# A change to a kernel

A Trainium2 kernel in raw Bass. Each change is traced through the code before it is run; then its result is given, and at the end why.

## The inputs

From the reference program:

~~~python
D_MODEL = 1024
BATCH = 1
SEQ = 256
DEPTH = 1
DEC_BATCH = 8
DEC_SEQ = 16
PAST_LEN = 512
CHUNK = 64
Q_BLOCK = 128
TOK_BLOCK = 128
EPS = 1e-6
H_A = 8
KVH_A = 2
GRP_A = H_A // KVH_A
DH_A = 64
H_IDX = 8
D_IDX = 64
TOPK_MAX = 256
H_B = 4
DK_B = 64
DV_B = 128
ROT_BASE = 10000.0
W_A = H_A * DH_A
W_B = H_B * DV_B
D_MIX = W_A + W_B
SPLIT_SIZES = (H_A * DH_A, KVH_A * DH_A, KVH_A * DH_A, H_IDX * D_IDX, D_IDX, H_IDX,
               H_B * DK_B, H_B * DK_B, H_B * DV_B, W_B)
D_IN = H_A * DH_A + 2 * KVH_A * DH_A + H_IDX * D_IDX + D_IDX + H_IDX + 2 * H_B * DK_B + H_B * DV_B + W_B
N_KEYS = 128
N_EXPERTS = N_KEYS * N_KEYS
PEER_HEADS = 8
PEER_TOPK = 16
D_PKEY = 256
D_PHALF = D_PKEY // 2
kernel_name = 'hybrid_dsa_retention_peer_stream_step'
_drawn_inputs = setup_inputs
def setup_inputs(seed: int = 0) -> dict:
    key = jax.random.key(seed)
    ks = jax.random.split(key, 16)
    def nrm(k, shape, s):
        return jax.random.normal(k, shape, jnp.float32) * s
    return {
        'x_prompt': nrm(ks[0], (BATCH, SEQ, D_MODEL), 1.0),
        'x_sample': nrm(ks[1], (DEC_BATCH, DEC_SEQ, D_MODEL), 1.0),
        'cache_attn_k': nrm(ks[2], (DEPTH, DEC_BATCH, PAST_LEN, KVH_A, DH_A), 1.0),
        'cache_attn_v': nrm(ks[3], (DEPTH, DEC_BATCH, PAST_LEN, KVH_A, DH_A), 1.0),
        'cache_idx_k': nrm(ks[4], (DEPTH, DEC_BATCH, PAST_LEN, D_IDX), 1.0),
        'state_retention': nrm(ks[5], (DEPTH, DEC_BATCH, H_B, DK_B, DV_B), 0.5),
        'ln1_g': 1.0 + nrm(ks[6], (DEPTH, D_MODEL), 0.02),
        'w_in': nrm(ks[7], (DEPTH, D_MODEL, D_IN), D_MODEL ** -0.5),
        'w_out': nrm(ks[8], (DEPTH, D_MIX, D_MODEL), D_MIX ** -0.5),
        'ln2_g': 1.0 + nrm(ks[9], (DEPTH, D_MODEL), 0.02),
        'peer_w_query': nrm(ks[10], (DEPTH, D_MODEL, PEER_HEADS * D_PKEY), D_MODEL ** -0.5),
        'peer_keys1': nrm(ks[11], (DEPTH, N_KEYS, D_PHALF), D_PHALF ** -0.5),
        'peer_keys2': nrm(ks[12], (DEPTH, N_KEYS, D_PHALF), D_PHALF ** -0.5),
        'peer_u': nrm(ks[13], (DEPTH, N_EXPERTS, D_MODEL), D_MODEL ** -0.5),
        'peer_v': nrm(ks[14], (DEPTH, N_EXPERTS, D_MODEL), PEER_HEADS ** -0.5),
        'ln_final_g': 1.0 + nrm(ks[15], (D_MODEL,), 0.02),
    }
def setup_inputs(seed=0):
    import zlib
    import numpy as np
    out = dict(_drawn_inputs(seed))
    spreads = {}
    factors = {}
    for name, (base, spread) in spreads.items():
        noise = np.random.default_rng([zlib.crc32(name.encode()), seed]).standard_normal(out[name].shape)
        drawn = base * np.exp(spread * noise) if base else spread * noise
        out[name] = jnp.asarray(drawn.astype(out[name].dtype))
    for name, factor in factors.items():
        out[name] = (out[name] * factor).astype(out[name].dtype)
    return out
~~~

## The kernel

This version passes the check below. Parts that the changes do not touch are left out, as marked.

~~~python
from contextlib import ExitStack
import numpy as np
import concourse.bass as bass
from concourse import mybir
F32 = mybir.dt.float32
BF16 = mybir.dt.bfloat16
U32 = mybir.dt.uint32
ALU = mybir.AluOpType
ACT = mybir.ActivationFunctionType
AX = mybir.AxisListType
P = 128
D = 1024
KC = D // P
TILES = 3
# ... lines 15 to 23 left out
HP, KP, NK = 8, 16, 128
UNITS = TILES * HP
# ... lines 26 to 64 left out
def build(nc, a, o):
    with ExitStack() as ctx:
        def sb(name, shape, dt=F32):
            return ctx.enter_context(nc.sbuf_tensor(name, shape, dt))
        def sem(name):
            return ctx.enter_context(nc.semaphore(name))
        x = sb("x", [P, TILES, D])
        ident = sb("ident", [P, P])
        ident_bf = sb("ident_bf", [P, P], BF16)
        pair = sb("pair", [P, P])
        side = sb("side", [P, 2])
        keysT = sb("keysT", [P, 2, NK])
        ids = sb("ids", [P, RING * KP], U32)
        gates = sb("gates", [P, RING * KP])
        kd = sb("kd", [P, 2 * HB + STREAMS * HB])
        m16 = sb("m16", [P, STEPS])
        iota = sb("iota", [P, KP])
        half4 = sb("half4", [P, HB])
        zdot = sb("zdot", [P, G])
        zact = sb("zact", [P, G])
        wgt = sb("wgt", [P, G])
        sumsq, ms, rstd = sb("sumsq", [P, 9]), sb("ms", [P, 9]), sb("rstd", [P, 9])
        bn6, mv = sb("bn6", [P, HB, 6]), sb("mv", [P, HB, 2])
        veps, rstd4 = sb("veps", [P, HB]), sb("rstd4", [P, HB])
        rowmax, negmax = sb("rowmax", [P, 8]), sb("negmax", [P, 8])
        esum, resum = sb("esum", [P, 8]), sb("resum", [P, 8])
        top8 = sb("top8", [P, 8])
        below, gsum, rgsum, euler = sb("below", [P, KP]), sb("gsum", [P, 1]), sb("rgsum", [P, 1]), sb("euler", [P, 1])
        rows = sb("rows", [P, 8, 2 * D])
        wt = sb("wt", [P, 6, KC * 512])
        masks = sb("masks", [P, 2 * D])
        work = sb("work", [P, 4128])
        keep = sb("keep", [P, 2048])
        last_ids = sb("last_ids", [P, 5], U32)
        root, half_sum = sb("root", [P, 1]), sb("half_sum", [P, 1])
        ps = ctx.enter_context(nc.psum_tensor("ps", [P, 8, 512], F32))
        psf = ps[:, :, :].rearrange("p b n -> p (b n)")
        rowf = rows[:, :, :].rearrange("p g n -> p (g n)")
        wtf = wt[:, :, :].rearrange("p s n -> p (s n)")
# ... lines 104 to 110 stand in the diff
        B = wtf[:, SLOT:3 * SLOT]
        C = wtf[:, 3 * SLOT:4 * SLOT]
        hT12 = at(B, 0, KC * 2 * P).rearrange("p (c t) -> p c t", c=KC)
        kT0 = at(B, 2048, 256).rearrange("p (s t) -> p s t", s=2)
        e8 = at(B, 2304, P)
        bar = at(B, 2432, 2 * P)
        hT0 = at(B, 2688, KC * P).rearrange("p (c t) -> p c t", c=KC)
        hnat = at(work, 0, 2 * D).rearrange("p (b n) -> p b n", b=2)
        g1b = at(work, 2048, D)
        w_kv = at(B, 3712, KC * NKV).rearrange("p (c n) -> p c n", c=KC)
        qiT0 = at(B, 3712, HI * P).rearrange("p (g h t) -> p g h t", h=HI, t=STEPS)
        WZ = 8 * 144
        relu0 = at(B, 6848, HI * P)
        score0 = at(B, 6144, P)
        bias0 = at(B, 6272, 64).bitcast(BF16)
        qaT0 = at(B, 6336, GRP * P).rearrange("p (g t) -> p g t", g=GRP)
        prob0 = at(B, 3712, 8 * P).rearrange("p (j t) -> p j t", j=8)
        probT0 = at(B, 6848, 8 * P)
        mixT0 = at(B, 4736, KC * P).rearrange("p (c t) -> p c t", c=KC)
        rot0 = at(work, 0, 512).rearrange("p (h e d) -> p h e d", h=2 * HB, e=2)
        prod0 = at(work, 512, 512)
        qT0 = at(work, 1536, 256).rearrange("p (s t) -> p s t", s=2)
        am0 = at(work, 1792, 512).rearrange("p (h i) -> p h i", h=HB)
        gs0 = at(work, 2304, 512)
        mixnat0 = at(work, 2816, 512)
        kvnat = (at(x[:, 1, :], 0, NKV), at(x[:, 1, :], NKV, NKV), at(x[:, 2, :], 0, NKV))
        kaT01 = at(x[:, 1, :], 2 * NKV, 2 * P)
        kaT2 = at(x[:, 2, :], NKV, P)
        kiw = at(x[:, 2, :], NKV + P, 2 * P)
        kiT2 = x[64:128, 2, NKV + P + 256:NKV + P + 384]
        wT2 = x[64:64 + HI, 2, NKV + P + 384:NKV + P + 512]
        g2b = at(keep, 0, D)
        vb0 = at(keep, 1024, 512)
        kdn0 = at(keep, 1536, 256).rearrange("p (h d) -> p h d", h=HB)
        cs_b = at(keep, 1792, 256).rearrange("p (t i q d) -> p t i q d", t=2, i=2, q=2)
        bias1 = at(keep, 1792, 128).bitcast(BF16)
        qiT1 = at(B, 7168, HI * P).rearrange("p (g h t) -> p g h t", h=HI, t=STEPS)
# ... lines 148 to 153 left out
        vb = {0: vb0, 1: at(B, 7552, 512), 2: at(C, 0, 512)}
# ... lines 155 to 183 left out
        qzb = at(B, 3712, D).rearrange("p (b k g t) -> p b k g t", b=STREAMS, k=KVH, g=GRP)
        selb = at(B, 2688, 512).bitcast(BF16).rearrange("p (b k t) -> p b k t", b=STREAMS, k=8)
        prob2 = at(B, 4736, 2 * 640).rearrange("p (b n) -> p b n", b=2)
        probT2 = at(B, 6016, 640)
        ckv = [at(C, off, 1024) for off in (2048, 3072, 0, 1024)]
        h2 = at(work, 0, D)
        h2r = [masks[:, :].rearrange("p (j n) -> p j n", j=2), at(B, 0, 2 * D).rearrange("p (j n) -> p j n", j=2),
               at(B, 2 * D, 2 * D).rearrange("p (j n) -> p j n", j=2)]
        h2T = at(work, 1024, D).rearrange("p (c t) -> p c t", c=KC)
        qT = at(work, 2048, 512).rearrange("p (b e t) -> p b e t", b=2, e=2)
        rest = (at(work, 2560, P), at(work, 3808, P))
        cand = at(work, 2688, 256)
        cand2 = at(work, 2944, 256)
        hot = at(work, 2688, 512).rearrange("p (e k r) -> p e k r", e=2, k=KP)
        diag = at(work, 3200, G * 64).rearrange("p (s n) -> p s n", s=G)
        spread = at(work, 3712, 2 * 2 * KP).rearrange("p (j e k) -> p j e k", j=2, e=2)
        flat = at(work, 3776, 2 * KP).rearrange("p (e k) -> p e k", e=2)
        top = at(work, 3936, 32).rearrange("p (e k) -> p e k", e=2)
        topi = at(work, 3968, 32).bitcast(U32).rearrange("p (e k) -> p e k", e=2)
        topf = at(work, 4000, 32).rearrange("p (e k) -> p e k", e=2)
        best = at(work, 4032, KP)
        besti = at(work, 4048, KP).bitcast(U32)
        rank = at(work, 4064, 32).bitcast(U32).rearrange("p (e k) -> p e k", e=2)
        rankf = at(work, 4096, 32).rearrange("p (e k) -> p e k", e=2)
        half_id = at(work, 3840, 32).rearrange("p (e k) -> p e k", e=2)
        ebest = at(work, 3808, 2 * KP).rearrange("p (b k) -> p b k", b=2)
        gfb = g2b
        ones = at(B, 4736, P)[0:1, :]
        def slot(region):
            return region.rearrange("p (c n) -> p c n", c=KC)
        held = {0: masks[:, :].rearrange("p (c n) -> p c n", n=256), 1: at(keep, D, D).rearrange("p (c n) -> p c n", n=256),
                2: at(B, 6656, 768).rearrange("p (c n) -> p c n", n=256), 3: at(B, 7872, 256).rearrange("p (c n) -> p c n", n=256)}
        def held_q(h, c):
            if h == 0:
                return held[0][:, c, :]
            return held[1][:, c, :] if c < 4 else held[2][:, c - 4, :] if c < 7 else held[3][:, 0, :]
# ... lines 220 to 232 stand in the diff
        cs_again, dm_again, s0_in, ret_in, gf_in = (sem(n) for n in ("cs_again", "dm_again", "s0_in", "ret_in", "gf_in"))
        cki_in = [sem(f"cki_in{i}") for i in range(4)]
        ckv_in = [sem(f"ckv_in{i}") for i in range(4)]
        dup_ps, h2r_set, h2r_in = sem("dup_ps"), sem("h2r_set"), sem("h2r_in")
        blank, warmed, half_set = sem("blank"), sem("warmed"), sem("half_set")
        kv_out, sp_out, ss_out, y_done = sem("kv_out"), sem("sp_out"), sem("ss_out"), sem("y_done")
        sqd, msd, rsd, hready, x1_done = (sem(n) for n in ("squares", "mean_square", "rstd", "h_ready", "x1_done"))
        gained = sem("x_gained")
        qmask_ps, qmask_set, dmask_set, same_set = (sem(n) for n in ("qmask_ps", "qmask_set", "dmask_set", "same_set"))
        half_ms, rooted, rsd_dve = sem("half_ms"), sem("rooted"), sem("rsd_dve")
        q_held = sem("q_held")
        v_landed = [sem(f"v_landed{i}") for i in range(3)]
        last_set = sem("last_set")
        y_half, half_sqd = sem("y_half"), sem("half_sqd")
        ones_set, gf_ps, gf_set = sem("ones_set"), sem("gf_ps"), sem("gf_set")
        ht_ps, ht_act, ht_dve = sem("ht_ps"), sem("ht_act"), sem("ht_dve")
        kv_ps, kv_sb, qi_ps, qi_sb, qa_ps, qa_sb = (sem(n) for n in ("kv_ps", "kv_sb", "qi_ps", "qi_sb", "qa_ps", "qa_sb"))
        vb_ps, vb_sb, qk_ps, rotated, gb_ps, gb_sb = (sem(n) for n in ("vb_ps", "vb_sb", "qk_ps", "rotated", "gb_ps", "gb_sb"))
        kt_ps, kt_sb, w_ps, wz_zero, wz_set = (sem(n) for n in ("kt_ps", "kt_sb", "w_ps", "wz_zero", "wz_set"))
        dots, relued, summed, scored, biased = (sem(n) for n in ("dots", "relued", "summed", "scored", "biased"))
        sc_ps, smax, expd, pscaled, pt_ps, pt_sb, pv_ps, pv_sb = (sem(n) for n in (
            "sc_ps", "smax", "expd", "pscaled", "pt_ps", "pt_sb", "pv_ps", "pv_sb"))
        rt_ps, rt_sb, s_ps, s_masked, kdec = (sem(n) for n in ("rt_ps", "rt_sb", "s_ps", "s_masked", "kdec"))
        o_ps, o_norm, o_var, o_rstd, sp_ps, sp_sb, ss_ps, ss_sb = (sem(n) for n in (
            "o_ps", "o_norm", "o_var", "o_rstd", "sp_ps", "sp_sb", "ss_ps", "ss_sb"))
        q_twice, qz_zero, qz_set, qz_used, kz_set = (sem(n) for n in ("q_twice", "qz_zero", "qz_set", "qz_used", "kz_set"))
        qzb_zero, qzb_set, sel_set = sem("qzb_zero"), sem("qzb_set"), sem("sel_set")
        mt_ps, mt_sb, wout = sem("mt_ps"), sem("mt_sb"), sem("wout")
        h2t_ps, h2t_act, h2t_dve = sem("h2t_ps"), sem("h2t_act"), sem("h2t_dve")
        q_ps, q_sb, sc2_ps, topped, best_set, gexp, chosen, spread_ps, picked = (sem(n) for n in (
            "q_ps", "q_sb", "sc2_ps", "topped", "best_set", "gexp", "chosen", "spread_ps", "picked"))
        dotted, gelued, weighed, diagd, acc, y_init, y_read, y_out = (sem(n) for n in (
            "dotted", "gelued", "weighed", "diagd", "acc", "y_init", "y_read", "y_out"))
        landed = [sem(f"landed{s}") for s in range(G)]
        chain = sem("dve_chain")
        DOTS, CACHE, OWN = (0, 2), 6, 14
        ATT = (0, 1, 3)
        PT = (0, 1, 5)
# ... lines 271 to 284 stand in the diff
            return {2: 10, 3: 24, 4: 34, 16: 232, 17: 248}.get(u, 16 * u - 34)
        def top16_at(u):
            return scores_at(u) + 3
        def gate_after(u):
            return top16_at(u) + (9 if u in FAST else 13) if u > 1 else 11
        def spread_at(u):
            return {1: 6, 2: 22, 15: 228, 16: 244}.get(u, 16 * u - 10)
        q_psum, sc_psum = ps[:, 4, 0:256], ps[:, 5, 0:256]
        def spread_psum(u):
            return ps[:, 5 if u else 4, 256:320]
        def own(u):
            return slice(u % RING * KP, (u % RING + 1) * KP)
        class Clock:
            now = -1
            def until(self, n):
                while self.now < n:
                    yield
            def tick(self, n, *gens):
                self.now = n
                for gen in gens:
                    next(gen, None)
        block = ctx.enter_context(nc.Block())
        @block.sync
        def _(sp):
            sp.dma_start(x[:, 0, :], a["x"][0]).then_inc(x_in[0], 16)
            sp.dma_start(g1b, a["ln1_g"].partition_broadcast(P)).then_inc(g1_in, 16)
            sp.dma_start(ident[:], a["ident"]).then_inc(ident_in, 16)
            sp.dma_start(w_kv.rearrange("p c n -> p (c n)"), a["w_kv"]).then_inc(w_in["kv"], 16)
            sp.dma_start(x[:, 1, :], a["x"][1]).then_inc(x_in[1], 16)
            sp.dma_start(at(rowf, 0, SLOT), a["w_qi"]).then_inc(w_in["qi"], 16)
            sp.dma_start(x[:, 2, :], a["x"][2]).then_inc(x_in[2], 16)
            for name, dst in (("e8", e8), ("bar", bar), ("pair", pair[:]), ("side", side[:]), ("m16", m16[:]),
                              ("iota", iota[:]), ("kd", kd[:]), ("cs", at(masks, 1536, 384)), ("dmask", at(masks, 0, 1024))):
                sp.dma_start(dst, a[name]).then_inc(small_in, 16)
            sp.dma_start(wt[:, 0, :], a["w_qa"]).then_inc(w_in["qa"], 16)
            for i, name in ((4, "qkb"), (3, "vb"), (5, "gb")):
                sp.dma_start(wt[:, i, :], a["w_" + name]).then_inc(w_in[name], 16)
            sp.dma_start(keysT[:, :, :].rearrange("p a b -> p (a b)"), a["keysT"]).then_inc(keys_in, 16)
            sp.dma_start(g2b, a["ln2_g"].partition_broadcast(P)).then_inc(keys_in, 16)
            for e in range(2):
                sp.dma_start(at(rowf, (2 + e) * SLOT, SLOT), a[f"w_out{e}"]).then_inc(w_in[f"out{e}"], 16)
# ... lines 326 to 337 stand in the diff
                for k, (c0, c1) in enumerate(((0, P), (P, 2 * P), (2 * P, 2 * P + DH))):
                    sp.dma_start(o["kv"][t][k], kvnat[t][:, c0:c1]).then_inc(kv_out, 16)
            sp.wait_ge(hready, TILES + 1)
            for q in range(2):
                for j in range(2):
                    sp.dma_start(h2r[0][64 * q:64 * q + 64, j, :], h2[64 * j:64 * j + 64, :]).then_inc(h2r_in, 16)
            load_q(1)
            sp.wait_ge(sc_ps, 3)
            sp.dma_start(at(keep, 1792, 256), a["cs"][:, 128:384]).then_inc(cs_again, 16)
            sp.wait_ge(y_init, 1)
            sp.dma_start(x[:, 0, :], a["dmask"]).then_inc(dm_again, 16)
            load_q(2)
# ... lines 350 to 363 stand in the diff
            sp.dma_start(s0, a["s0"].rearrange("e d q h v -> (e d) q h v")).then_inc(s0_in, 16)
            sp.dma_start(qtab, a["qtab"]).then_inc(ret_in, 16)
            load_q(4)
            sp.wait_ge(ss_sb, HB)
            sp.dma_start(o["state_s"].rearrange("e d q h v -> (e d) q h v"), s0).then_inc(ss_out, 16)
            def load_ckv(b):
                for k in range(2):
                    sp.dma_start(ckv[b % 4][:, k * PAST:(k + 1) * PAST], a["ckv"][b][k]).then_inc(ckv_in[b % 4], 16)
            load_ckv(0)
            load_ckv(1)
            sp.wait_ge(mt_ps, TILES)
            load_ckv(2)
            load_ckv(3)
            for b in range(4, STREAMS):
                sp.wait_ge(pv_ps, ATT[2] + b - 3)
                load_ckv(b)
                if b == 4:
                    load_q(5)
            sp.wait_ge(pv_ps, ATT[2] + STREAMS)
            sp.dma_start(x[:, 2, :], a["x"][2]).then_inc(x_again[2], 16)
            load_q(6)
            sp.wait_ge(hready, 2 * TILES)
            sp.dma_start(gfb[0:1, :], a["ln_final_g"].partition_broadcast(1)).then_inc(gf_in, 16)
            sp.wait_ge(y_out, 1)
            sp.dma_start(o["y"][0], x[:, 0, :]).then_inc(y_done, 16)
            sp.wait_ge(y_out, 2)
            sp.dma_start(o["y"][1], x[:, 1, :]).then_inc(y_done, 16)
            sp.wait_ge(y_out, 3)
            sp.dma_start(o["y"][2][:, 512:D], x[:, 2, 512:D]).then_inc(y_done, 16)
            sp.wait_ge(sp_out, 16)
            sp.wait_ge(ss_out, 16)
            sp.wait_ge(y_done, 16 * 4)
        @block.gpsimd
        def _(pool):
            def take_rstd(n):
                pool.wait_ge(msd, n + 1)
                pool.tensor_tensor(rstd[:, n:n + 1], ms[:, n:n + 1], half4[:, 0:1], ALU.pow).then_inc(rsd, 1)
            def group_rstd(t):
                pool.wait_ge(o_var, t + 1)
                pool.tensor_tensor(rstd4[:], veps[:], half4[:], ALU.pow).then_inc(o_rstd, 1)
            pool.memset(euler[:], float(np.e))
            pool.memset(half4[:], -0.5).then_inc(half_set, 1)
            pool.wait_ge(half_set, 1)
            for n in range(TILES):
                take_rstd(n)
            pool.wait_ge(kv_ps, TILES)
            pool.memset(wz, 0.0).then_inc(wz_zero, 1)
            group_rstd(0)
            pool.wait_ge(wout, 2)
            pool.memset(wz, 0.0).then_inc(wz_zero, 1)
            take_rstd(H2_STAT[0])
            def gate_exp(u):
                pool.wait_ge(best_set, u + 1)
                pool.tensor_tensor(ebest[:, u % 2, :], euler[:, 0:1].broadcast_to([P, KP]), below[:], ALU.pow).then_inc(gexp, 1)
            gate_exp(0)
            gates_after = {gate_after(u): u for u in range(1, UNITS)}
            def gather(n):
# ... lines 421 to 428 stand in the diff
                    ap=ids[:, own(n // KP).start + n % KP:own(n // KP).start + n % KP + 1], axis=0)).then_inc(landed[s], 16)
            def gather_last():
                first = UNITS * KP - 4
                pool.wait_ge(last_set, 1)
                half = [bass.IndirectOffsetOnAxis(ap=last_ids[:, j:j + 1], axis=0) for j in range(4)]
                quarter = bass.IndirectOffsetOnAxis(ap=last_ids[:, 4:5], axis=0)
                halves = a["uv"].rearrange("n (i d) -> (n i) d", i=2)
                quarters = a["uv"].rearrange("n (i d) -> (n i) d", i=4)
                for j in range(4):
                    pool.wait_ge(acc, (first + j - G) // 2 + 1)
                    s = (first + j) % G
                    pool.indirect_dma_start(row[s][:, 0:D], None, halves, half[j]).then_inc(landed[s], 16)
                for j in range(3):
                    s = (first + j) % G
                    pool.indirect_dma_start(row[s][:, D:2 * D], None, halves, half[j], element_offset=D).then_inc(v_landed[j // 2], 16)
                for e in range(2):
                    s = (first + 3) % G
                    pool.indirect_dma_start(row[s][:, D + e * 512:D + (e + 1) * 512], None, quarters, quarter,
                                            element_offset=D + e * 512).then_inc(v_landed[1 + e], 16)
            for n in range(UNITS * KP):
                if n < UNITS * KP - 4:
                    gather(n)
                elif n == UNITS * KP - 4:
                    gather_last()
                if n in gates_after:
                    gate_exp(gates_after[n])
                if n == 48:
                    group_rstd(1)
                if n == 50:
                    pool.wait_ge(o_ps, 2)
                    pool.memset(wz, 0.0).then_inc(wz_zero, 1)
                if n == 81:
                    take_rstd(H2_STAT[1])
                if n == 103:
                    pool.wait_ge(same_set, 1)
                    pool.wait_ge(summed, OWN + 2)
# ... lines 465 to 482 left out
        def _(pe):
# ... lines 484 to 509 left out
            def index_queries(t, bank, j0, j1):
# ... lines 511 to 513 left out
                if j1 == 4:
                    last.then_inc(qi_ps, 1)
# ... lines 516 to 521 left out
            pe.wait_ge(w_in["kv"], 16)
            keys_values(0)
            pe.wait_ge(w_in["qi"], 16)
# ... lines 525 to 532 left out
            pe.wait_ge(w_in["qa"], 16)
# ... lines 534 to 557 left out
            pe.wait_ge(w_in["qkb"], 16)
# ... lines 559 to 568 left out
            pe.wait_ge(w_in["vb"], 16)
# ... lines 570 to 584 left out
            pe.wait_ge(w_in["gb"], 16)
# ... lines 586 to 602 left out
            def out_part(t, e, c):
                mixed, w, bank = (mixT, w_out, 1 + e) if t else (mixT0, w_out0, 4 + e)
# ... lines 605 to 610 left out
            for e in range(2):
                pe.wait_ge(w_in[f"out{e}"], 16)
# ... lines 613 to 643 left out
                    pe.wait_ge(biased, 2)
                for k in range(KVH):
                    mm(ps[:, SCORES1[c][k], :], ident_bf[:],
                       bias1.rearrange("p (g t) -> p g t", g=1).broadcast_to([P, 2, 256]), True, False)
                for g in range(2):
                    for k in range(KVH):
                        r = slice(64 * k, 64 * k + 64)
                        last = mm(ps[:, SCORES1[c][k], g * 256:(g + 1) * 256], qaT[1][r, 2 * c + g, :], kaT01[r, :], False, g == 1)
                last.then_inc(sc_ps, 1)
            def h2_t(t):
                if t == 0:
                    pe.wait_ge(gained, 2)
                    pe.wait_ge(sqd, H2_STAT[0] + 1)
                else:
                    pe.wait_ge(hready, TILES + t + 1)
                if t == 1:
                    pe.wait_ge(gb_sb, 3)
                    pe.wait_ge(mt_sb, 2)
                if t == 2:
                    pe.wait_ge(pv_sb, ATT[2] + STREAMS)
                for c in range(KC):
                    last = tr(ps[:, 3 * (c // 4), (c % 4) * P:(c % 4 + 1) * P], h2[:, c * P:(c + 1) * P])
                last.then_inc(h2t_ps, 1)
            def query_part(u, part):
                t, h = divmod(u, HP)
                if part == 0:
                    if h == 0:
                        pe.wait_ge(h2t_act, t + 1)
                        pe.wait_ge(h2t_dve, t + 1)
                    if u == 0:
                        pe.wait_ge(x1_done, 2)
                    if u >= 1:
                        pe.wait_ge(q_sb, u)
                    if u == 1:
                        pe.wait_ge(picked, 1)
                    k = q_load(u)
# ... lines 680 to 686 stand in the diff
                    last = mm(q_psum[:, e * P:(e + 1) * P], head[:, e * P:(e + 1) * P], h2T[:, c, :], c == 0, c == KC - 1)
                if part == 7:
                    last.then_inc(q_ps, 1)
            def query(u):
                for part in range(8):
                    query_part(u, part)
            def query_scores(u):
                if u == 0:
                    pe.wait_ge(keys_in, 32)
                if u >= 1:
                    pe.wait_ge(topped, u)
                if u >= 2:
                    pe.wait_ge(picked, u if u - 1 in AHEAD else u - 1)
                pe.wait_ge(q_sb, u + 1)
                for e in range(2):
                    last = mm(sc_psum[:, e * P:(e + 1) * P], qT[:, u % 2, e, :], keysT[:, e, :])
                last.then_inc(sc2_ps, 1)
            def spread_out(u):
                pe.wait_ge(chosen, u + 1)
                if u == 0:
                    pe.wait_ge(q_sb, 1)
                elif u not in AHEAD:
                    pe.wait_ge(topped, min(u + 2, UNITS))
                mm(spread_psum(u), pair[:], spread.rearrange("p j e k -> p (j e k)")).then_inc(spread_ps, 1)
            def y_start(t):
                if t == 1:
                    pe.wait_ge(y_read, 1)
                if t == 2:
                    pe.wait_ge(h2r_set, 8)
                pe.wait_ge(x1_done, 2 * t + 2)
                for e in range(2):
                    last = mm(ps[:, Y_BANK[t] + e, :], ident[:], x[:, t, e * 512:(e + 1) * 512], True, False)
                last.then_inc(y_init, 1)
            def add_experts(n, stop=False):
                pe.wait_ge(diagd, n + 2)
                for e in range(2):
                    if n == UNITS * KP - 4 and e == 0:
                        pe.wait_ge(v_landed[0], 32)
                    if n == UNITS * KP - 2:
# ... lines 726 to 732 left out
                if UNITS * KP - 12 <= n < UNITS * KP - 4:
                    for i in range(13 if n == UNITS * KP - 6 else 5):
# ... lines 735 to 771 left out
            def next_queries():
                for u in range(2, UNITS):
                    yield from until(q_at(u))
                    for part in range(8):
                        query_part(u, part)
                        if part == 7 or part == 3 and u > 3 or part % 2 and u not in HURRIED:
                            yield
            def next_scores():
                for u in range(2, UNITS):
                    yield from until(scores_at(u))
                    query_scores(u)
            def next_spreads():
                for u in range(1, UNITS):
                    yield from until(spread_at(u))
                    spread_out(u)
            PROJECTIONS = ((14, "qkb", 1, 3), (24, "vb", 1, 3), (30, "vb", 2, 2),
                           (36, "gb", 1, 3), (42, "qkb", 2, 2), (48, "gb", 2, 3))
            def projections():
                for start, name, t, bank in PROJECTIONS:
                    yield from until(start)
                    w, s = {"qkb": (w_qkb, qk_ps), "vb": (w_vb, vb_ps), "gb": (w_gb, gb_ps)}[name]
# ... lines 793 to 824 left out
            def retention_1():
                yield from until(26)
                pe.wait_ge(rotated, 2)
                for s in range(4):
                    last = tr(ps[:, 0, s * P:(s + 1) * P], rot[1][:, 2 * s:2 * s + 2, :, :])
                last.then_inc(rt_ps, 1)
                yield from until(32)
                pe.wait_ge(rt_sb, 2)
                pe.wait_ge(pv_sb, 2)
                for h in range(HB):
                    r = slice(64 * (h % 2), 64 * (h % 2) + 64)
                    mm(ps[:, h % 2, (h // 2) * 256:(h // 2) * 256 + P], rT1[r, 2 + h // 2, :], rT1[r, h // 2, :])
                    last = mm(ps[:, h % 2, (h // 2) * 256 + P:(h // 2) * 256 + 256], kT0[r, h // 2, :], rT1[r, h // 2, :])
                last.then_inc(s_ps, 1)
                yield from until(38)
                pe.wait_ge(s_masked, 2)
                pe.wait_ge(vb_sb, 2)
                for h in range(HB):
                    mm(ps[:, 0, h * P:(h + 1) * P], am1[:, h, P:2 * P], vb0[:, h * P:(h + 1) * P], True, False)
                    last = mm(ps[:, 0, h * P:(h + 1) * P], am1[:, h, 0:P], vb[1][:, h * P:(h + 1) * P], False, True)
                last.then_inc(o_ps, 1)
                yield
                pe.wait_ge(kdec, 2)
                for q in range(2):
                    for t in range(2):
                        kdn = kdn1 if t else kdn0
                        last = mm(ps[:, 1, q * 256:(q + 1) * 256], kdn[:, 2 * q:2 * q + 2, :],
                                  vb[t][:, q * 256:(q + 1) * 256], t == 0, t == 1)
                last.then_inc(sp_ps, 1)
                yield from until(48)
                mix_t(1)
            def later_out(t, per):
                pe.wait_ge(mt_sb, t + 1)
                pe.wait_ge(pv_sb, ATT[t + 1] if t == 1 else ATT[2] + STREAMS)
                if t == 1:
                    pe.wait_ge(sp_sb, 2)
                for e in range(2):
# ... lines 862 to 868 stand in the diff
                            yield
            def retention_2():
                pe.wait_ge(q_twice, 2)
                pe.wait_ge(scored, 4)
                pe.wait_ge(h2r_set, 4)
                for h in range(HB):
                    last = tr(ps[:, 0, h * P:(h + 1) * P], rotq2[:, h, :, :, :])
                last.then_inc(rt_ps, 1)
                for s in range(2):
                    last = tr(ps[:, 1, s * P:(s + 1) * P], rot[2][:, HB + 2 * s:HB + 2 * s + 2, :, :])
                last.then_inc(rt_ps, 1)
                yield from until(106)
                pe.wait_ge(qmask_set, 1)
                pe.wait_ge(rt_sb, 4)
                pe.wait_ge(scored, 4)
                for h in range(HB):
                    r = slice(64 * (h % 2), 64 * (h % 2) + 64)
                    last = mm(ps[:, 2 + h % 2, (h // 2) * P:(h // 2 + 1) * P], kTs[r, h // 2, :], qTd[r, h, :])
                last.then_inc(s_ps, 1)
                yield from until(110)
                pe.wait_ge(s_masked, 3)
                pe.wait_ge(s0_in, 16)
                pe.wait_ge(rt_sb, 4)
                for h in range(HB):
                    mm(ps[:, 0, h * P:(h + 1) * P], am2[:, h, :], vb[2][:, h * P:(h + 1) * P], True, False)
                    pe.wait_ge(qz_set, h + 1)
                    for q in range(4):
                        last = mm(ps[:, 0, h * P:(h + 1) * P], qz[:, h % 2, q * P:(q + 1) * P], s0[:, q, h, :], False, q == 3)
                    last.then_inc(qz_used, 1)
                    if h == 1:
                        yield from until(114)
            def states_2():
                pe.wait_ge(kz_set, 4)
                pe.wait_ge(o_norm, 3)
                for q in range(4):
                    for h in range(HB):
                        last = mm(ps[:, q, h * P:(h + 1) * P], kz[q][:, h, :, :], vb[2][:, h * P:(h + 1) * P])
# ... lines 906 to 1050 left out
            for n in range(0, UNITS * KP, 2):
# ... lines 1052 to 1057 left out
        def _(act):
# ... lines 1059 to 1067 left out
            def first_take(t):
                act.wait_ge(ht_ps, t + 1)
                dst = hT12[:, 0:4, (t - 1) * P:t * P] if t else hT0[:, 0:4, :]
                copy(dst, bank4(2 * (t % 2))).then_inc(ht_act, 1)
# ... lines 1072 to 1080 left out
            def index_queries(t, dst, bank):
                act.wait_ge(qi_ps, t + 1)
                for e in range(2):
                    ins = copy(dst[:, :, e::2, :].rearrange("p g j t -> p j g t"),
# ... lines 1085 to 1112 left out
            def h2_take(t):
                act.wait_ge(h2t_ps, t + 1)
                if t > 0:
                    act.wait_ge(q_ps, t * HP)
                copy(h2T[:, 0:4, :], bank4(0)).then_inc(h2t_act, 1)
            def take_q(u):
                act.wait_ge(q_ps, u + 1)
# ... lines 1120 to 1171 left out
            def next_queries():
                for u in range(2, UNITS):
                    yield from until(take_at(u))
                    take_q(u)
            def natural():
                for start, dst, t, bank, s, done, func in ((33, vb, 1, 3, vb_ps, vb_sb, ACT.Copy), (39, vb, 2, 2, vb_ps, vb_sb, ACT.Copy),
# ... lines 1178 to 1180 left out
                    A(dst[t], ps[:, bank, :], func).then_inc(done, 1)
# ... lines 1182 to 1281 left out
                    ins.then_inc(kz_set, 1)
                yield from until(142)
                mix_take(2)
                yield from until(145)
                act.wait_ge(qzb_zero, 1)
                for k in range(KVH):
                    r = slice(64 * k, 64 * k + 64)
                    copy(qzb[r, :, k, :, :], qaT[2][r, :, :].rearrange("p g (b t) -> p b g t", b=STREAMS)).then_inc(qzb_set, 1)
                    yield
                copy(selb, ident_bf[:].rearrange("p (b a t) -> p b a t", b=STREAMS, a=1).broadcast_to(
                    [P, STREAMS, 8, STEPS])).then_inc(sel_set, 1)
                for b in range(STREAMS):
                    yield from until(ATT2 + 5 + 6 * b)
                    exp_2(b)
                    if b > 0:
                        yield from until(ATT2 + 7 + 6 * b)
                        values_2(b - 1)
                    yield from until(ATT2 + 10 + 6 * b)
                    prob_t2(b)
                yield from until(ATT2 + 13 + 6 * (STREAMS - 1))
                values_2(STREAMS - 1)
                yield from until(ATT2 + 61)
                act.wait_ge(x1_done, 6)
                square(H2_STAT[2], x[:, 2, :], h2)
                yield from until(ATT2 + 69)
                h2_take(2)
                for i in range(4):
                    yield from until(ATT2 + 78 + i)
                    twice(2, i, i)
                yield from until(247)
                act.wait_ge(gf_ps, 1)
                copy(gfb, psf[:, 1024:2048]).then_inc(gf_set, 1)
            def y_take(t):
                act.wait_ge(acc, (t + 1) * HP * KP // 2)
                copy(x[:, t, :], psf[:, 6 * 512:8 * 512]).then_inc(y_read, 1)
            def y_square(t):
                act.wait_ge(y_read, t + 1)
# ... lines 1319 to 1325 stand in the diff
                    if part < 3:
                        copy(held[h][:, c:c + 4, :], slab[:, c:c + 4, h * 256:h * 256 + 256]).then_inc(q_held, 1)
                    else:
                        act.wait_ge(ss_out, 16)
                        copy(held[2], slab[:, 4:7, 256:512]).then_inc(q_held, 1)
                        copy(held[3], slab[:, 7:8, 256:512]).then_inc(q_held, 1)
                    yield
            gens = (next_queries(), background(), natural(), keep_queries())
            for n in range(4):
                weigh(n)
            later_qa(0)
            for n in range(4, 6):
                weigh(n)
            later_qa(1)
            for n in range(UNITS * KP):
                t = n // (HP * KP)
                if n > 5:
                    weigh(n)
                if n == t * HP * KP + 1 and t > 0:
                    y_take(t - 1)
                clock.tick(n, *gens)
                if n == t * HP * KP + 3 and t > 0:
                    y_square(t - 1)
            A(root[:], euler[:], ACT.Sqrt)
            act.wait_ge(y_half, 1)
            A(h2r[2][:, 1, 0:512], ps[:, 0, :], ACT.Square, scale=D ** -0.5, accum_out=sumsq[:, 0:1]).then_inc(half_sqd, 1)
            act.wait_ge(acc, UNITS * KP // 2)
            A(h2r[2][:, 1, 512:D], ps[:, 1, :], ACT.Square, scale=D ** -0.5,
              accum_out=sumsq[:, Y_STAT[2]:Y_STAT[2] + 1]).then_inc(sqd, 1)
            act.wait_ge(sqd, Y_STAT[2] + 1)
            act.wait_ge(half_ms, 1)
            A(root[:], sumsq[:, Y_STAT[2]:Y_STAT[2] + 1], ACT.Sqrt, bias=half_sum[:]).then_inc(rooted, 1)
            act.wait_ge(rsd_dve, 1)
            act.wait_ge(gained, 3)
            A(x[:, 2, 0:512], x[:, 2, 0:512], ACT.Copy, scale=rstd[:, Y_STAT[2]:Y_STAT[2] + 1]).then_inc(sqd, 1)
            act.wait_ge(sqd, Y_STAT[2] + 2)
            act.dma_start(o["y"][2][:, 0:512], x[:, 2, 0:512]).then_inc(y_done, 16)
        @block.vector
        def _(dve):
            V = nc.vector
            count = {}
            def then(ins, s=chain):
                key = s.name
                count[key] = count.get(key, 0) + 1
# ... lines 1370 to 1379 left out
            def set_weights(dst, c0=0, bank=2):
                then(V.tensor_tensor(
                    dst.rearrange("p (g s) -> p g s", s=144)[:, :, 0:STEPS],
# ... lines 1383 to 1408 left out
            def rotate(t, bank, cs, scratch):
                dve.wait_ge(qk_ps, t + 1)
                src = ps[:, bank, :].rearrange("p (q h e d) -> p q h e d", q=2, h=HB, e=2)
                dst = rot[t].rearrange("p (q h) e d -> p q h e d", q=2)
                prod = scratch.rearrange("p (e i h d) -> p e i h d", e=2, i=2, h=HB)
                for q in range(2):
# ... lines 1415 to 1419 left out
                    V.tensor_tensor(dst[:, q, :, 0, :], prod[:, 0, 0, :, :], prod[:, 1, 1, :, :], ALU.subtract)
                    ins = V.tensor_tensor(dst[:, q, :, 1, :], prod[:, 0, 1, :, :], prod[:, 1, 0, :, :], ALU.add)
# ... lines 1422 to 1450 left out
            def h2_take(t):
                dve.wait_ge(h2t_ps, t + 1)
                if t > 0:
                    dve.wait_ge(q_ps, t * HP)
# ... lines 1455 to 1522 left out
            def spread_take(u):
# ... lines 1524 to 1530 left out
                if u == UNITS - 1:
# ... lines 1532 to 1546 left out
            def first_take(t):
                dve.wait_ge(ht_ps, t + 1)
                dst = hT12[:, 4:8, (t - 1) * P:t * P] if t else hT0[:, 4:8, :]
                then(V.tensor_copy(dst, bank4(2 * (t % 2) + 1)), ht_dve)
# ... lines 1551 to 1611 left out
            def next_top16():
# ... lines 1613 to 1616 left out
                for u in range(2, UNITS):
                    yield from until(top16_at(u))
                    for i, _ in enumerate(top16(u)):
                        if u not in FAST or i % 2:
                            yield
            def next_spreads():
                for u in range(1, UNITS):
# ... lines 1624 to 1755 left out
            for n in range(UNITS * KP):
# ... lines 1757 to 1759 left out
                elif n % (HP * KP) == 0:
# ... lines 1761 to 1777 left out
def kernel(x_prompt, x_sample, cache_attn_k, cache_attn_v, cache_idx_k, state_retention, ln1_g, w_in, w_out, ln2_g,
# ... lines 1779 to 1783 left out
    w, wo, wq = (np.asarray(v)[0] for v in (w_in, w_out, peer_w_query))
# ... lines 1785 to 1805 left out
    for e in range(2):
        arrays[f"w_out{e}"] = chunked(wo[rows_out][:, e * 512:(e + 1) * 512])
    for j in range(4):
        arrays[f"w_q{j}"] = chunked(wq[:, j * 512:(j + 1) * 512])
# ... lines 1810 to 1817 left out
    outs["kv"] = [[outs["k"][t], outs["v"][t], outs["ki"][t]] for t in range(TILES)]
# ... lines 1819 to 1828 left out
~~~

## The check

Each version is built for the chip and then run in the instruction-level simulator with its race detector on. The run must end, and the outputs must be finite and agree with the reference within bounds. A version can fail by a data race, a semaphore race, a deadlock, NaN or inf, wrong values, a read of memory that it has not written, or a refusal by the build. The simulator fills memory that was never written with NaN and refuses most reads of bytes that still belong to an earlier tile. The race detector takes semaphore waits and drains, with what follows from them, as order. Queue order serves between TensorE's matmuls and transposes, except in the row-tile case below; on another engine it does not order a compute instruction's write after an earlier compute instruction's read, whatever the distance. It also counts as data races, when nothing orders them, two engines on one PSUM bank and 32-partition quadrant, reads included; two matmuls from different row tiles of one tiling mode into one bank and quadrant; and two Pool instructions in which different Q7 cores both read or both write the same 16 partitions, the cores being counted from each operand's start partition. A wait on an engine's compute instruction covers its earlier compute instructions. Most reads of SBUF or PSUM bytes last written under another tensor's name are refused, padding included.

## Change 1, to the kernel above

~~~diff
--- before.py
+++ after.py
@@ -104,7 +104,7 @@
         SLOT = KC * 512
         def at(region, off, n):
             return region[:, off:off + n]
-        PLACE = (4, 5, 6, 7, 0, 1)
+        PLACE = (6, 7, 0, 1, 2, 3)
         row = [rows[:, place, :] for place in PLACE]
         dmask_a = at(masks, 0, HB * 2 * P).rearrange("p (h i) -> p h i", h=HB)
         cs_a = at(masks, 1536, TILES * 2 * 2 * DK // 2).rearrange("p (t i q d) -> p t i q d", t=TILES, i=2, q=2)
@@ -220,13 +220,13 @@
         def w_q(k):
             if k == 0:
                 return slot(at(rowf, SLOT, SLOT))
-            return slot(wt[:, 0 if k < 6 else 3, :])
+            return slot(wt[:, Q_SLOT[k], :])
         w_qi, w_qa = slot(at(rowf, 0, SLOT)), slot(wt[:, 0, :])
         w_out0 = (slot(at(rowf, 2 * SLOT, SLOT)), slot(at(rowf, 3 * SLOT, SLOT)))
         w_vb, w_qkb, w_gb = slot(wt[:, 3, :]), slot(wt[:, 4, :]), slot(wt[:, 5, :])
-        w_out = (slot(wt[:, 4, :]), slot(wt[:, 5, :]))
-        w_in = {n: sem("w_" + n) for n in ("kv", "qi", "qa", "vb", "qkb", "gb", "out0", "out1", "out2", "out3")}
-        q_in = [sem(f"q_in{i}") for i in range(2)]
+        w_out = (w_out0[0], slot(wt[:, 5, :]))
+        w_in = {n: sem("w_" + n) for n in ("kv", "qi", "qa", "vb", "qkb", "gb", "out0", "out1", "out3")}
+        q_in = [sem(f"q_in{i}") for i in range(3)]
         x_in = [sem(f"x_in{t}") for t in range(TILES)]
         x_again = [sem(f"x_again{t}") for t in range(TILES)]
         g1_in, ident_in, small_in, keys_in = (sem(n) for n in ("g1_in", "ident_in", "small_in", "keys_in"))
@@ -271,14 +271,16 @@
         H2_STAT, Y_STAT = (3, 4, 6), (5, 7, 8)
         ATT2 = 154
         Y_BANK = (6, 6, 0)
-        Q_LOADS = (0, 1, 2, 3, 2, 1, 3)
+        Q_LOADS = (0, 1, 2, 3, 1, 0, 2)
+        Q_SLOT = (None, 0, 0, 4, 0, 0, 3)
+        Q_SEM = ((0, 1), (0, 2), (0, 3), (1, 1), (0, 4), (0, 5), (2, 1))
         HELD = len(Q_LOADS)
         def q_load(u):
             t, h = divmod(u, HP)
-            return ((0, 1, 2, 3), (3, 4, 0, 5), (5, 0, HELD, 6))[t][h // 2]
-        AHEAD, HURRIED, FAST = (1, 2, 15, 16), (2, 3, 8, 16), (2, 3, 16, 17, 18)
+            return ((0, 1, 2, 3), (2, 3, 4, 5), (5, 3, HELD, 6))[t][h // 2]
+        AHEAD, HURRIED, FAST = (1, 2, 15, 16), (2, 3, 6, 8, 16), (2, 3, 16, 17, 18)
         def q_at(u):
-            return {2: 8, 3: 10, 4: 20, 8: 88, 16: 224, 17: 230}.get(u, 16 * u - 48)
+            return {2: 8, 3: 10, 4: 20, 6: 54, 8: 88, 16: 224, 17: 230}.get(u, 16 * u - 48)
         def take_at(u):
             return q_at(u) + (3 if u == 2 else 5 if u in HURRIED else 11)
         def scores_at(u):
@@ -326,12 +328,13 @@
             def load_q(k):
                 if k == 1:
                     sp.wait_ge(qa_ps, 3)
-                elif 1 < k < 6:
-                    sp.wait_ge(q_ps, [u for u in range(UNITS) if q_load(u) == k - 1][-1] + 1)
+                elif k in (2, 4, 5):
+                    before = {2: 1, 4: 2, 5: 4}[k]
+                    sp.wait_ge(q_ps, [u for u in range(UNITS) if q_load(u) == before][-1] + 1)
                 if k == 5:
                     sp.wait_ge(q_held, 5)
-                dst = wt[:, 0 if k < 6 else 3, :] if k else at(rowf, SLOT, SLOT)
-                sp.dma_start(dst, a[f"w_q{Q_LOADS[k]}"]).then_inc(q_in[k // 6], 16)
+                dst = wt[:, Q_SLOT[k], :] if k else at(rowf, SLOT, SLOT)
+                sp.dma_start(dst, a[f"w_q{Q_LOADS[k]}"]).then_inc(q_in[Q_SEM[k][0]], 16)
             load_q(0)
             sp.wait_ge(kv_sb, TILES)
             for t in range(TILES):
@@ -350,14 +353,13 @@
             sp.wait_ge(pv_ps, 3)
             sp.wait_ge(kv_out, 16 * 9)
             sp.dma_start(x[:, 1, :], a["x"][1]).then_inc(x_again[1], 16)
-            load_q(3)
             sp.wait_ge(vb_sb, 3)
             for b in range(STREAMS // 2):
                 sp.dma_start(cki[:, b, :], a["cki"][2 * b:2 * b + 2].rearrange("e d t -> (e d) t")).then_inc(cki_in[b], 16)
             sp.wait_ge(sp_sb, 2)
             sp.dma_start(o["state_p"], snp).then_inc(sp_out, 16)
             sp.wait_ge(qk_ps, 3)
-            sp.dma_start(wt[:, 4, :], a["w_out0"]).then_inc(w_in["out2"], 16)
+            load_q(3)
             sp.wait_ge(gb_ps, 3)
             sp.dma_start(wt[:, 5, :], a["w_out1"]).then_inc(w_in["out3"], 16)
             sp.wait_ge(summed, OWN + 2)
@@ -421,8 +423,10 @@
                 s = n % G
                 if n % KP == 0:
                     pool.wait_ge(picked, n // KP + 1)
+                if n == 2:
+                    pool.wait_ge(qi_ps, 3)
                 if n == 4:
-                    pool.wait_ge(qi_ps, 3)
+                    pool.wait_ge(q_ps, 2)
                 if n >= G:
                     pool.wait_ge(acc, (n - G) // 2 + 1)
                 pool.indirect_dma_start(row[s], None, a["uv"], bass.IndirectOffsetOnAxis(
@@ -680,7 +684,7 @@
                     if k == HELD:
                         pe.wait_ge(q_held, 5)
                     else:
-                        pe.wait_ge(q_in[k // 6], 16 * (k + 1 if k < 6 else 1))
+                        pe.wait_ge(q_in[Q_SEM[k][0]], 16 * Q_SEM[k][1])
                 e, c0 = part // 4, part % 4 * 2
                 for c in (c0, c0 + 1):
                     head = held_q(h % 2, c) if q_load(u) == HELD else w_q(q_load(u))[:, c, h % 2 * 256:h % 2 * 256 + 256]
@@ -862,7 +866,7 @@
                     if t == 1 and e == 1:
                         yield from until(64)
                         pe.wait_ge(x1_done, 3)
-                    pe.wait_ge(w_in[f"out{2 + e}"], 16)
+                    pe.wait_ge(w_in["out3" if e else "out0"], 16)
                     for c in range(KC):
                         out_part(t, e, c)
                         if c % per == per - 1 or c == KC - 1:
@@ -1319,7 +1323,7 @@
                 square(Y_STAT[t], x[:, t, :], h2r[t][:, 0, :])
             def keep_queries():
                 yield from until(150)
-                act.wait_ge(q_in[0], 16 * 5)
+                act.wait_ge(q_in[0], 16 * 4)
                 slab = w_q(4)
                 for part in range(4):
                     h, c = divmod(4 * part, KC)
~~~

### Trace

1. Hunks in order.
- `PLACE` goes from (4,5,6,7,0,1) to (6,7,0,1,2,3), so gather rows 0..5 change places in `rows`.
- `w_q(k)` takes its slot from `Q_SLOT`. `w_out[0]` becomes `w_out0[0]` (rowf 2*SLOT, places 4,5). `out2` goes, and `q_in` has 3 semaphores.
- `Q_LOADS`, `Q_SLOT`, `Q_SEM` and `q_load` are new tables. Unit 6 joins `HURRIED`, with `q_at(6)` = 54.
- `load_q` gets new waits, destinations and semaphores.
- On sync, `load_q(3)` replaces the w_out0 reload into wt slot 4, after `qk_ps` 3.
- Pool: `qi_ps` 3 moves to n == 2, and `q_ps` 2 is added at n == 4.
- PE: the `q_in` wait comes from the table, and `later_out` waits on `out0`/`out3`.
- ACT: `keep_queries` waits for 16*4.

2. Places. SLOT is 4096 floats and a place is 2048, so rowf slot 0 is places 0,1 (`w_qi`), slot 1 is 2,3 (`w_q(0)`), slot 2 is 4,5 (`w_out0[0]`) and slot 3 is 6,7 (`w_out0[1]`). Could left-out views already live in places 2,3? In the old table load 0 was used at t = 2 (`(5, 0, HELD, 6)`), and rowf SLOT was its only copy, so those places had to hold weights until unit 19. Nothing else could live there between its load and the last units. That closes the question for places 2,3. Places 4,5 were gather rows from n = 0 on, so nothing lasting lived there either; now only `w_out0[0]` does.

3. First gathers. Rows 0,1 write places 6,7, over `w_out0[1]`. Pool waits `picked` 1. That depends on unit 0's query, whose first part waits `x1_done` 2, after both output halves of tile 0, so PE's reads are over. Rows 2,3 write places 0,1 after `pool.wait_ge(qi_ps, 3)`, which covers all three tiles' reads of `w_qi`. Rows 4,5 write places 2,3 after `q_ps` 2. With the new `q_load`, load 0 serves only units 0 and 1 of tile 0, so `q_ps` 2 is exactly its last read. PE waited for load 0's data before reading, so the DMA write is ordered too. From n = 6 on, `acc` guards each ring slot as before.

4. Can the earlier Pool waits close a cycle? ACT runs `weigh(0..3)`, then `later_qa(0)`, then `weigh(4), weigh(5)`. Now `weigh(2)` needs gather 2, which needs `qi_ps` 3. A cycle would close if PE's third index query sat behind something that ACT gives only in `later_qa(0)`, or behind `add_experts(2)`. The prelude of PE and ACT is left out. The printed waits order `qi` weights before `qa`, and the split `j0, j1` form suggests filling gaps before the loop, but this is not proved. For `q_ps` 2: `next_queries` begins at u = 2, so unit 1 is queried outside that generator, and its spread is due at tick 6. Its own waits are `q_sb` 1, `picked` 1 and load 0's `q_in[0]` 16, none needing gather 4. No cycle appears in printed lines; a residual risk stays with the left-out prelude.

5. Which head blocks are used? `Q_LOADS` = (0,1,2,3,1,0,2). Tile 0 uses loads 0,1,2,3, blocks 0,1,2,3. Tile 1 uses (2,3,4,5), blocks 2,3,1,0. Tile 2 uses (5,3,HELD,6), blocks 0,3,held,2, and held is copied from `w_q(4)`, block 1. Each tile meets each block once. Heads share `keysT` and are summed, so their order changes rounding only. Values close.

6. Slot 0 of wt. Load 1 waits `qa_ps` 3. Load 2 waits for the last unit with load 1: u = 3, `q_ps` 4. Load 4 waits for the last with load 2: units 4,5,8,9, so `q_ps` 10. Load 5 waits for load 4's last: units 12,13, so `q_ps` 14, and also `q_held` 5 (three copies with one each, the last part with two). Each overwrite follows PE's and ACT's last reads.

7. Semaphore values. `q_in[0]` receives loads 0,1,2,4,5, giving 16,32,48,64,80, which match `Q_SEM` counts 1,2,3,4,5. `q_in[1]` receives load 3 and `q_in[2]` load 6, 16 each. Mixed fills: the Trainium skill's DMA page warns that two DMAs in flight on one semaphore can satisfy a wait early. Load 2 is issued after `q_ps` 4, past load 1's wait; load 4 after `q_ps` 10, past every wait for 48 (units 4,5,8,9); load 5 after unit 13 and `q_held` 5, past PE's and ACT's waits for 64. Loads 0 and 1 keep their old relation: the first is needed by units 0,1, and load 1's issue still waits `hready` 4 and `qa_ps` 3. The old later re-wait for 16 is gone. ACT's 64 is precisely load 4.

8. Slot 4. `w_qkb` is last read when `qk_ps` reaches 3, and sync waits that before `load_q(3)`, so k = 3 needs no further wait inside. Readers are units 6,7,10,11 and 18,19. `w_out[0]` no longer uses it. Old contents lasted through `later_out(2)`; no printed line writes slot 4 afterwards.

9. Does unit 6 deadlock on load 3? PE reaches unit 6 at tick 54. Sync needs `pv_ps` 3 (the old load 3, for a query at tick 48, already sat behind it), `vb_sb` 3 (ACT from 39), `sp_sb` 2 (its matmuls follow `until(38)`) and `qk_ps` 3 (projection starts at 42, the next at 48). All PE work falls before 54. The tick of the `sp_sb` copy is left out; `later_out(1)` also waits for it. Hurried unit 6 yields at parts 3 and 7, ending at tick 56; `take_at(6)` = 54+5 = 59, as it was (48+11), and scores come at 62. `q_sb` 6 comes from `take_at(5)` = 43, before 54. No bank use moves apart from bank 4's query, which only `take_q(5)` and `take_q(6)` bracket.

10. Removing `load_q(3)` from before the cki DMAs removes an implied `q_ps` 6. Do cki writes lose an order? The following `vb_sb` 3 wait remains and covers `vb_ps` 3 and the `w_vb` reads. The `cki` view is left out; unit 5 (tick 32) is a PE milestone near that of vb 2 (tick 30), so little can depend on it.

11. Later sync order. `load_q(4)` waits `q_ps` 10, as before, and `q_at(9)` = 96. `load_q(5)` now waits for 14, with unit 13 at tick 160, while `load_ckv(4)` before it needs `pv_ps` 4, around ATT2+11 = 165. Unit 14 is due at 176. Streams 5 and on get their cache afterwards, and unit 13 waits only on load 4, already landed. No cycle.

12. `later_out` with t = 1,2 reads `w_out0[0]`, filled from array `w_out0`, the same array the old reload used. `out0` at 16 is sufficient, and nothing gathers into places 4,5. Slot 5 with `out3` is unchanged.

13. Weighing: the counts, blocks, slots and last uses agree throughout. The riskiest new access is gather rows 4,5 over `w_q(0)`, closed by `pool.wait_ge(q_ps, 2)` together with load 0 serving only units 0,1. The remaining risks are an unseen cycle through `qi_ps` 3 at n == 2 and the `sp_sb` tick before unit 6. The forecast is that the version passes.

Verdict before the run: it passes the check (chance of passing: 79 in 100).

### Result

The version passed the check. It also gave the right result on a Trainium2 chip.

## Why change 1 passed

A near version deadlocked:

~~~text
DeadlockException: Deadlock detected!
simulate(): machine quiescent with 31 timeline(s) still parked — deadlock:
  Core 0: PE waits for ACT, ACT waits for PE.
  Core 0: PE is stuck at I-2713 (Matmult, kernel.py:489): q_sb (Sem229) is 6 and must be >= 7. ACT I-4914 (Activation, kernel.py:1064) would add 1, but comes 11 instructions after I-4895, where ACT is stuck; 17 more instructions would add to it.
  Core 0: ACT is stuck at I-4895 (EventSemaphore, just before kernel.py:1064): dots (Sem188) is 8 and must be >= 9. PE I-2726 (Matmult, kernel.py:489) would add 1, but comes 10 instructions after I-2713, w
~~~

From that version to this one:

~~~diff
--- before.py
+++ after.py
@@ -279,7 +279,7 @@
             t, h = divmod(u, HP)
             return ((0, 1, 2, 3), (2, 3, 4, 5), (5, 3, HELD, 6))[t][h // 2]
-        AHEAD, HURRIED, FAST = (1, 2, 15, 16), (2, 3, 8, 16), (2, 3, 16, 17, 18)
+        AHEAD, HURRIED, FAST = (1, 2, 15, 16), (2, 3, 6, 8, 16), (2, 3, 16, 17, 18)
         def q_at(u):
-            return {2: 8, 3: 10, 4: 20, 6: 56, 8: 88, 16: 224, 17: 230}.get(u, 16 * u - 48)
+            return {2: 8, 3: 10, 4: 20, 6: 54, 8: 88, 16: 224, 17: 230}.get(u, 16 * u - 48)
         def take_at(u):
             return q_at(u) + (3 if u == 2 else 5 if u in HURRIED else 11)
~~~

The place most easily broken is unit 6. Load 3 moved behind `sp.wait_ge(sp_sb, 2)` and `sp.wait_ge(qk_ps, 3)`, so its query starts later than the old tick 48. The scores still start at `16 * u - 34` = 62, and `query_scores(6)` waits `q_sb` 7.

In the near version unit 6 was not in `HURRIED`, so `take_at(6)` = 56 + 11 = 67, after 62. PE stopped with "q_sb (Sem229) is 6 and must be >= 7". The message's one ACT adder plus "17 more" make 18, the takes of units 6 to 23, so the missing one is unit 6's. ACT was parked on `dots` 9, which PE adds only after the stuck matmult. The printed message does not name `query_scores`; that pairing is likely, from the count and the ticks.

Here `HURRIED` holds 6 and `q_at(6)` = 54. PE finishes the query at tick 56, ACT takes it at 54 + 5 = 59, and 59 precedes 62, as the old 48 + 11 did. The rule comes from the code: both engines walk in-order tick schedules, so the take must stand in ACT's stream before anything that needs PE work placed after the scores.

The slots hold too: `load_q(3)` follows the last `w_qkb` read, and gather rows 4,5 wait `q_ps` 2.

The trace in hindsight. The forecast was right. Step 9 decided it: it recounted the hurried unit 6, ending at tick 56, `take_at(6)` = 59 and scores at 62, the ordering the near version lacked. It treated this as one check of several, and step 13 ranked other risks higher.

Step 4 rested on the left-out prelude, step 9 on the unprinted tick of the `sp_sb` copy, and step 10 on the left-out `cki` view ("so little can depend on it" is a guess). The pass settles these doubts for the simulator; the chip run gave right results but does not by itself prove every order.

To carry over. When a query or other producer is moved to a later tick in such hand-placed schedules, recompute the derived take tick on the other engine and check that the take still stands in that engine's stream before anything that needs work placed after the consumer that waits for it.
